# Two-layer modulated transformer with retention, forgetting attention and top-two expert routing

A Trainium2 kernel in Tile, and a series of changes to it. Each change is traced through the code, then its result is given.

The kernel runs a retention layer with a feed-forward block, then a forgetting-attention layer, then a mixture of eight experts with two chosen per token, and a final norm. Weights arrive through `Stream`: `nc.sync` loads raw tiles into a ring, and each item without a `use` is split into a high and a low F32R part, so that its matmuls run in three passes into PSUM banks of the tags "mm" and "at". Side work such as `gather`, `turn` and `scatter` is written as generators, and `tick`, called once in each `stream.half`, advances every generator on `side` by one step. For an expert, `gather` selects up to 128 tokens by a one-hot matrix, `down` accumulates the output in two banks, and `scatter` adds it back to `htok`; `overflow` handles any tokens past 128. Tile derives the semaphores from the tile accesses, and a tag's slot count decides how many of its tiles can be live together.

## The inputs

The reference program's inputs, by name, type and shape:

~~~text
x: float32 [1, 256, 1024]
c: float32 [1, 1024]
ada_w: float32 [2, 1024, 6144]
ada_b: float32 [2, 6144]
norm_g: float32 [2, 2, 1024]
ret_w_in: float32 [1, 1024, 6144]
ret_w_o: float32 [1, 2048, 1024]
kv_ada_w: float32 [1024, 2048]
kv_ada_b: float32 [2048]
kv_norm_g: float32 [1024]
fox_w_kv: float32 [1024, 2048]
fox_w_f: float32 [1024, 16]
fox_b_f: float32 [16]
fox_w_qg: float32 [1, 1024, 2048]
fox_w_o: float32 [1, 1024, 1024]
ffn_w_gate: float32 [1, 1024, 2816]
ffn_w_up: float32 [1, 1024, 2816]
ffn_w_down: float32 [1, 2816, 1024]
router_w: float32 [1, 1024, 8]
router_b: float32 [1, 8]
moe_w_gate: float32 [1, 8, 1024, 3584]
moe_w_up: float32 [1, 8, 1024, 3584]
moe_w_down: float32 [1, 8, 3584, 1024]
final_ada_w: float32 [1024, 2048]
final_ada_b: float32 [2048]
final_norm_g: float32 [1024]
~~~

## The kernel

This version passes the check below. Parts that the changes do not touch are left out, as marked.

~~~python
from contextlib import ExitStack
from functools import partial
import numpy as np
import concourse.bass as bass
import concourse.tile as tile
from concourse import mybir
from concourse._compat import with_exitstack
F32 = mybir.dt.float32
F32R = mybir.dt.float32r
I32 = mybir.dt.int32
AF = mybir.ActivationFunctionType
OP = mybir.AluOpType
AX = mybir.AxisListType
PSUM = bass.MemoryType.PSUM
D, S, KT, TT = 1024, 256, 8, 2
EPS = 1e-6
RH, CHUNK = 4, 64
FH = 16
DFF, NE, DFE = 2816, 8, 3584
NEG = -1e30
def constants():
    f = np.float32
# ... lines 23 to 41 left out
def trunk(ctx: ExitStack, tc: tile.TileContext, x, c, ada_w, ada_b, norm_g, ret_w_in, ret_w_o,
# ... lines 43 to 47 left out
    def pool(name, bufs=1, **kw):
        return tc.tile_pool(name=name, bufs=bufs, reuse_waits="tile", **kw)
# ... lines 50 to 52 left out
    BANKS = {"mm": 4, "at": 4}
    def bank(shape, name="pm", tag="mm"):
        return ps.tile(shape, F32, tag=tag, bufs=BANKS[tag], name=name)
    def row_bcast(src, offset, n):
        return bass.AP(tensor=src.tensor, offset=src.offset + offset, ap=[[0, 128], [1, n]])
    def rearr(src, offset, pitch, kt, n):
        return bass.AP(tensor=src.tensor, offset=src.offset + offset,
                       ap=[[pitch, 128], [128 * pitch, kt], [1, n]])
    class Ring:
        def __init__(self, tag, dtype, n):
            self.tag, self.dtype, self.n = tag, dtype, 0
            self.base, self.more, self.phase = [(wp, n)], [], None
        def extend(self, p, n, phase):
            self.more, self.phase, self.n = [(p, n)], phase, 0
        def size(self, phase):
            return sum(k for _, k in self.slots(phase))
        def slots(self, phase):
            return (self.more if phase is not None and phase == self.phase else []) + self.base
        def tile(self, shape, phase=None):
            slots = self.slots(phase)
            i = self.n % sum(k for _, k in slots)
            self.n += 1
            for p, k in slots:
                if i < k:
                    return p.tile(shape, self.dtype, tag=self.tag, bufs=k, name=self.tag)
                i -= k
    NR, NW = 4, 6
    rawr, hir, lor = Ring("raw", F32, NR), Ring("whi", F32R, NW), Ring("wlo", F32R, NW)
    class Stream:
        def __init__(self):
            self.items, self.loaded, self.used, self.h = [], 0, 0, 0
            self.raws, self.made, self.spare = {}, [], 2
        def load(self, upto):
            while self.loaded < min(upto, len(self.items)):
                it = self.items[self.loaded]
                raw = rawr.tile(it["shape"], it.get("phase"))
                nc.sync.dma_start(raw, it["src"])
                self.raws[self.loaded] = raw
                self.loaded += 1
        def step(self, later):
# ... lines 93 to 107 left out
            hi = hir.tile(hs, it["phase"])
            act.copy(hi, part)
            lo = lor.tile(hs, it["phase"])
# ... lines 111 to 115 left out
        def done(self):
            del self.raws[self.used]
            self.used += 1
        def fill(self, spare, steps):
            later = []
            while self.used < len(self.items) and steps > 0:
                it = self.items[self.used]
                if "use" not in it and len(self.made) >= hir.size(it["phase"]) - spare:
                    break
                self.step(later)
                steps -= 1
            return later
        def half(self, steps=3):
            while not self.made:
                self.start()
            w = self.made.pop(0)
            later = self.fill(self.spare, steps)
            tick()
            for f in later:
                f()
            return w
        def start(self):
            later = []
            self.step(later)
            for f in later:
                f()
    stream = Stream()
    side, queue = [], []
    def tick():
        for g in side[::-1]:
            if next(g, "end") == "end":
                side.remove(g)
        if queue:
            g = queue.pop(0)
            if next(g, "end") != "end":
                side.append(g)
    def flush():
        while side or queue:
            tick()
    def split(hi, lo, src):
        act.copy(hi, src)
        vec.tensor_tensor(lo, src, hi.bitcast(F32), op=OP.subtract)
# ... lines 158 to 164 left out
    crow = xp.tile([8, 128], F32, name="crow")
    nc.sync.dma_start(crow, c.rearrange("b (k p) -> (b k) p", p=128))
    cm = keep.tile([128, 904], F32, name="cm")
# ... lines 168 to 170 left out
    xt = xp.tile([128, TT, D], F32, name="xt")
    nc.sync.dma_start(xt, x.rearrange("b (t p) d -> p (b t) d", p=128))
    invd = keep.tile([128, 1], F32, name="invd")
    vec.memset(invd, 1.0 / D)
    epsc = keep.tile([128, 1], F32, name="epsc")
    vec.memset(epsc, EPS)
    csil = keep.tile([128, KT], F32, name="csil")
    vcol = keep.tile([128, 152], F32, name="vcol")
    ng = lambda i: vcol[:, 112 + i * 8:120 + i * 8]
    kvg = vcol[:, 144:152]
    hT = np1.tile([128, KT, S], F32, name="hT")
    wf = keep.tile([128, KT, FH], F32, name="wf")
    bf = keep.tile([128, FH], F32, name="bf")
    rw = keep.tile([128, KT, NE], F32, name="rw")
    rb_ = keep.tile([NE, 1], F32, name="rb_")
    cols, rowp, early_rows = {}, [], []
    def ada_add(acc, raw, kt, kt0=0):
        if kt == kt0:
            vec.tensor_scalar(acc, raw[:, kt % 2, :], csil[:, kt:kt + 1], None, op0=OP.mult)
        else:
            vec.scalar_tensor_tensor(acc, raw[:, kt % 2, :], csil[:, kt:kt + 1], acc, op0=OP.mult, op1=OP.add)
    def ada_acc():
        return np1.tile([128, D], F32, tag="adaacc", bufs=4, name="adaacc")
    def ada_col(acc, key, bias):
# ... lines 195 to 199 left out
        t = keep.tile([128, 8], F32, name=f"ada_{key}")
# ... lines 201 to 206 left out
    def ada_row(acc, key, off, plus, times):
        t = keep.tile([128, D], F32, name=key)
        off_t = rowp[0].tile([128, D], F32, tag="rowb", name="rowb")
# ... lines 210 to 217 left out
        if times is not None:
            g = rowp[0].tile([128, D], F32, tag="rowb", name="rowg")
# ... lines 220 to 225 left out
    def col_sum(m, block, v, start, stop):
        if start and m % 4 == 0:
            pcs.append(bank([128, 4], name="pc", tag="at"))
        mm(pcs[m // 4][:, m % 4:m % 4 + 1], block, v, start=start and m % 4 == 0, stop=stop, skip_group_check=True)
# ... lines 230 to 233 left out
        def use(raw, kt):
            if kt in on_pe:
                for m in range(8):
                    col_sum(m, raw[:, kt % 2, m * 128:(m + 1) * 128], csil[:, kt:kt + 1], kt == on_pe[0], False)
                return
            if name == "sc1" or kt < KT - 2:
                ada_add(acc, raw, kt, 1 if 0 in on_pe else 0)
                return
            sl = slice(kt % 2 * 512, kt % 2 * 512 + 512)
            for k in range(2):
                vec.scalar_tensor_tensor(acc[:, sl], raw[:, k, sl], csil[:, KT - 2 + k:KT - 1 + k], acc[:, sl],
                                         op0=OP.mult, op1=OP.add)
        return [dict(src=rearr(src, off + s * 256 * pitch, pitch, 2, D), shape=[128, 2, D],
                     use=lambda raw, k, s=s: use(raw, 2 * s + k)) for s in range(4)]
    ADA = ("sh1", "sc1", "g1", "sh2", "sc2", "g2")
    def ada_src(l, name):
        i = ADA.index(name)
        return ada_w, l * D * 6 * D + i * D, 6 * D, vcol[:, l * 48 + i * 8:l * 48 + i * 8 + 8]
    kept = []
    def gap():
        if kept:
            g = kept.pop(0)
            next(g)
            next(g)
            queue.append(g)
            queue.extend(kept)
            kept.clear()
# ... lines 261 to 267 left out
                def late():
                    yield
                    yield
                    yield from finish(hold["acc"])
# ... lines 272 to 279 left out
    def ada_cols(l, name, keep_back=False):
        src, off, pitch, bias = ada_src(l, name)
        return ada_items(src, off, pitch, lambda acc: ada_col(acc, f"{name}_{l}", bias), keep_back)
    def kv_cols(i, key, keep_back=False):
        return ada_items(kv_ada_w, i * D, 2 * D,
                         lambda acc: ada_col(acc, key, vcol[:, 96 + i * 8:104 + i * 8]), keep_back)
    def rows(src, off, pitch, key, bias, plus, times):
        return ada_items(src, off, pitch, lambda acc: ada_row(acc, key, bias, plus, times), rows=True)
    def gain(key, g, name):
        t = keep.tile([128, KT], F32, name=name)
        vec.scalar_tensor_tensor(t, cols[key], 1.0, g, op0=OP.add, op1=OP.mult)
        return t
    K8, K4, K2 = ([128, KT, 256], "n"), ([128, 4, 512], "k"), ([128, 2, D], "n")
    def want(src, offset, pitch, kind, phase=None):
        shape, by = kind
        return [dict(src=rearr(src, offset, pitch, shape[1], shape[2]), shape=shape, by=by, phase=phase)]
    def want4(src, offset, pitch, phase=None):
        return sum((want(src, offset + hf * 512 * pitch, pitch, K4, phase) for hf in range(2)), [])
    def mixed(weights, others, lo, hi):
        res, done = [], 0
        for i, w in enumerate(weights):
            res.append(w)
            upto = min(len(others), max(0, -(-len(others) * (i + 1 - lo) // max(1, hi - lo))))
            res += others[done:upto]
            done = max(done, upto)
        return res + others[done:]
    NJ, EJ = DFF // 256, DFE // 512
# ... lines 307 to 346 left out
    def rsqrt(p, v, shape, name):
        iv = p.tile(shape, I32, name=name + "i", tag="rs_i", bufs=2)
        y = p.tile(shape, F32, name=name + "y", tag="rs_y", bufs=2)
        t = p.tile(shape, F32, name=name + "t", tag="rs_t", bufs=2)
# ... lines 351 to 359 left out
    def newton(r, u, v):
        vec.reciprocal(r, v)
        vec.tensor_tensor(u, u, r, op=OP.mult)
        vec.tensor_tensor(u, u, r, op=OP.mult)
        vec.scalar_tensor_tensor(r, u, 1.5, r, op0=OP.add, op1=OP.mult)
    class Norm:
        def __init__(self, p):
            self.p, self.sq, self.n = p, [], 0
            self.st = bank([128, TT], name="st", tag="at")
            self.v = p.tile([128, TT], F32, name="nv")
        def square(self, kt):
            if kt == 0:
                act.activation(self.v[:, 0:1], epsc, AF.Sqrt)
            sq = self.p.tile([128, S], F32, tag="mt", bufs=8, name="sq")
            act.activation(sq, hT[:, kt, :], AF.Square)
            self.sq.append(sq)
        def sum(self, upto=KT):
            while self.n < min(upto, len(self.sq)):
                for t in range(TT):
                    mm(self.st[:, t:t + 1], self.sq[self.n][:, t * 128:(t + 1) * 128], invd,
                       start=(self.n == 0 and t == 0), stop=(self.n == KT - 1), skip_group_check=True)
                self.n += 1
        def finish(self, fillers=(gap, gap)):
# ... lines 383 to 387 left out
            r = p.tile([128, TT], F32, name="nr")
            u = p.tile([128, TT], F32, name="nu")
            vec.tensor_scalar(u, self.st, EPS, -0.5, op0=OP.add, op1=OP.mult)
            newton(r, u, v)
            dg = p.tile([128, TT, 128], F32, name="dg")
# ... lines 393 to 397 left out
        def modulate(self, g, sh, hi, lo=None):
            ts = []
            for kt in range(KT):
                t = self.p.tile([128, S], F32, tag="mt", bufs=8, name="mt")
# ... lines 402 to 411 left out
    def run(gen):
        for _ in gen:
            pass
    PASSES = ((0, 0), (1, 0), (0, 1))
    def proj_b(dst, xs, first=False):
        if first:
            w = [stream.half(), stream.half()]
# ... lines 419 to 430 left out
    def proj_a(dsts, w, xs, kt0, nk, first, last):
        for t, dst in enumerate(dsts):
            for k in range(nk):
                for i, (a, b) in enumerate(PASSES):
                    mm(dst, xs[b][:, kt0 + k, t * 128:t * 128 + 128], w[a][:, k, :],
                       start=(first and k == 0 and i == 0), stop=(last and k == nk - 1 and i == 2))
    def proj_a4(dsts, xs):
        for i in range(4):
            proj_a(dsts, stream.half(), xs, i * 2, 2, i == 0, i == 3)
# ... lines 440 to 455 left out
    def accs():
        return [bank([128, 2, S], name=f"acc{i}") for i in range(4)]
    vrow = xp.tile([128, 2, 128], F32, name="vrow")
# ... lines 459 to 494 left out
    with ExitStack() as st:
        rp = st.enter_context(rpool("rp"))
        ah = rp.tile([128, KT, S], F32R, name="ah")
        al = rp.tile([128, KT, S], F32R, name="al")
        sh = keep.tile([128, KT], F32, name="ada_sh1_0")
# ... lines 500 to 507 left out
        for m in range(8):
            col_sum(m, first["sh1"][:, m * 128:(m + 1) * 128], ones[:, 0:1], False, True)
        for n, pc in enumerate(pcs):
            vec.tensor_tensor(sh[:, n * 4:n * 4 + 4], pc, vcol[:, n * 4:n * 4 + 4], op=OP.add)
            los[n]()
        run(shift)
        rot = rp.tile([128, 2, S], F32, name="rot")
# ... lines 515 to 517 left out
        def rotary(name, first=False):
            pq = bank([128, 2, S], name="pq")
            proj_b(pq, xs, first)
            t1 = rp.tile([128, 2, S], F32, tag="rt1", name="rt1")
            t2 = rp.tile([128, 2, S], F32, tag="rt2", name="rt2")
            q = rp.tile([128, 2, S], F32, tag=name, bufs=2, name=name)
            vec.tensor_tensor(t1, pq, rot[:, None, 0, :].to_broadcast([128, 2, S]), op=OP.mult)
            vec.tensor_tensor(t2, pq, rot[:, None, 1, :].to_broadcast([128, 2, S]), op=OP.mult)
            vec.tensor_tensor(q[:, 0, :], t1[:, 0, :], t2[:, 1, :], op=OP.subtract)
            vec.tensor_tensor(q[:, 1, :], t1[:, 1, :], t2[:, 0, :], op=OP.add)
            return q
        def token_major(name, fn):
            dst = [bank([128, 512], name="pa") for _ in range(TT)]
            proj_a4(dst, xs)
            o = rp.tile([128, TT, 512], F32, tag=name, bufs=2, name=name)
            for t in range(TT):
                act.activation(o[:, t, :], dst[t], fn)
            return o
        def mix(h, q, k, v, sg, dec):
            pst = bank([128, 384], name="pst", tag="at")
            for d in range(2):
                mm(pst[:, 0:256], k[:, d, 0:128], q[:, d, :], start=(d == 0), stop=(d == 1))
            for d in range(2):
                mm(pst[:, 256:384], k[:, d, 128:256], q[:, d, 128:256], start=(d == 0), stop=(d == 1))
            sd = rp.tile([128, 384], F32, tag="sd", bufs=1, name="sd")
            vec.tensor_tensor(sd, pst, dec, op=OP.mult)
            yield
            yield
            po = [bank([128, 512], name="po", tag="at") for _ in range(TT)]
            mm(po[0], sd[:, 0:128], v[:, 0, :], start=True, stop=True)
            mm(po[1], sd[:, 128:256], v[:, 0, :], start=True, stop=False)
            mm(po[1], sd[:, 256:384], v[:, 1, :], start=False, stop=True)
            mv = rp.tile([128, TT, 2], F32, tag="mv", bufs=2, name="mv")
            for t in range(TT):
                bs = rp.tile([128, 6], F32, tag="bs", bufs=2, name="bs")
                vec.bn_stats(bs, po[t])
                vec.bn_aggr(mv[:, t, :], bs)
            var = rp.tile([128, TT], F32, tag="var", bufs=2, name="var")
# ... lines 556 to 564 left out
            zh = rp.tile([128, 4, S], F32R, tag="zh", bufs=3, name="zh")
            zl = rp.tile([128, 4, S], F32R, tag="zl", bufs=3, name="zl")
            zs[h] = (zh, zl)
            for kk in range(0, 4, 2):
                pz = bank([128, 2, S], name="pz", tag="at")
                for j in range(2):
                    for t in range(TT):
                        nc.tensor.transpose(pz[:, j, t * 128:(t + 1) * 128],
                                            sg[:, t, (kk + j) * 128:(kk + j + 1) * 128], ident)
                split(zh[:, kk:kk + 2, :], zl[:, kk:kk + 2, :], pz)
                yield
        for h in range(RH):
# ... lines 577 to 582 left out
            dec = rp.tile([128, 384], F32, tag="dec", bufs=2, name="dec")
# ... lines 584 to 588 left out
        for h in range(RH):
            for kk in range(0, 4, 2):
                last = h == RH - 1 and kk == 2
                if last:
                    flush()
                    norm = Norm(np1)
                zh, zl = zs[h]
                out_acc(acc, (zh[:, kk:kk + 2, :], zl[:, kk:kk + 2, :]), 2, h == 0 and kk == 0, last,
                        cols.get("g1_0"), norm)
        norm.finish()
    with ExitStack() as st:
        fp = st.enter_context(rpool("fp"))
        mh = fp.tile([128, KT, S], F32R, name="mh")
        ml = fp.tile([128, KT, S], F32R, name="ml")
# ... lines 603 to 606 left out
        for j in range(NJ + 1):
            if j < NJ:
                pg = bank([128, 2, S], name="pg", tag="at")
                proj_b(pg, xs, j == 0)
                hd = fp.tile([128, 2, S], F32, tag="hd", bufs=2, name="hd")
                act.activation(hd, pg, AF.Silu)
                pu = bank([128, 2, S], name="pu", tag="at")
                proj_b(pu, xs)
                vec.tensor_tensor(hd, pu, hd, op=OP.mult)
                hh = fp.tile([128, 2, S], F32R, tag="hh", bufs=2, name="hh")
                hl = fp.tile([128, 2, S], F32R, tag="hl", bufs=2, name="hl")
                split(hh, hl, hd)
                hid.append((hh, hl))
            if j:
                last = j == NJ
# ... lines 622 to 626 left out
    with ExitStack() as st:
        xp2 = st.enter_context(rpool("xp2"))
        kh = xp2.tile([128, KT, S], F32R, tag="kh", name="kh")
        kl = xp2.tile([128, KT, S], F32R, tag="kl", name="kl")
        qh = xp2.tile([128, KT, S], F32R, name="qh")
        ql = xp2.tile([128, KT, S], F32R, name="ql")
        rowp.append(xp2)
        side += early_rows
        Gk, Gq = gain("kvsc", kvg, "Gkv"), gain("sc1_1", ng(2), "G10")
        run(norm.modulate(Gk, cols["kvsh"], kh, kl))
        kv, xs = (kh, kl), (qh, ql)
        S3 = [128, TT, FH]
        Ft = xp2.tile(S3, F32, name="Ft")
        Fh = xp2.tile([FH, 384], F32R, name="Fh")
        Fl = xp2.tile([FH, 384], F32R, name="Fl")
        nsel = xp2.tile([FH, FH], F32R, name="nsel")
        wfh = xp2.tile([128, KT, FH], F32R, name="wfh")
        wfl = xp2.tile([128, KT, FH], F32R, name="wfl")
        def forget():
            pfT = bank([FH, S], name="pfT", tag="at")
            for i, (a, b) in enumerate(PASSES):
                for kt in range(KT):
                    mm(pfT, (wfh, wfl)[a][:, kt, :], kv[b][:, kt, :], start=(i == 0 and kt == 0),
                       stop=(i == 2 and kt == KT - 1))
            fT = xp2.tile([128, S], F32, tag="fz2", bufs=2, name="fT")[0:FH, :]
            act.copy(fT, pfT)
            yield
            yield
            pf = bank(S3, name="pf", tag="at")
            for t in range(TT):
                nc.tensor.transpose(pf[:, t, :], fT[:, t * 128:(t + 1) * 128], ident[0:FH, 0:FH])
            fz, fa, fe, fu, fl, fr = (xp2.tile(S3, F32, name=n) for n in ("fz", "fa", "fe", "fu", "fl", "fr"))
# ... lines 659 to 677 left out
            yield
            pF = bank(S3, name="pF", tag="at")
            mm(pF[:, 0, :], tri, fz[:, 0, :], start=True, stop=True)
            mm(pF[:, 1, :], ones, fz[:, 0, :], start=True, stop=False)
# ... lines 682 to 684 left out
            yield
            pFT = bank([FH, 384], name="pFT", tag="at")
            for i, t in enumerate((0, 0, 1)):
                nc.tensor.transpose(pFT[:, i * 128:(i + 1) * 128], Ft[:, t, :], ident)
            split(Fh, Fl, pFT)
            yield
        def early():
            yield from norm.modulate(Gq, cols["sh1_1"], qh, ql)
        kT = xp2.tile([128, KT, S], F32, name="fkT")
        def keys(j):
            pk = bank([128, 2, S], name="pk")
            proj_b(pk, kv, j == 0)
            act.copy(kT[:, 2 * j:2 * j + 2, :], pk)
        def queries(j):
            pk = bank([128, 2, S], name="pk")
            proj_b(pk, xs)
            q = xp2.tile([128, 2, S], F32, tag="fqT", bufs=2, name="fqT")
            act.activation(q, pk, AF.Copy, scale=0.125)
            return q
        def inverse(sg):
            yield
            for n in range(4):
                part = sg[:, n * 128:(n + 1) * 128]
                vec.tensor_scalar(part, part, 1.0, None, op0=OP.add)
                vec.reciprocal(part, part)
                yield
        def out_gates(j):
            pk = bank([128, 2, S], name="pk")
            proj_b(pk, xs)
            sg = xp2.tile([128, 2, S], F32, tag="fsg", bufs=2, name="fsg")
            act.activation(sg, pk, AF.Exp, scale=-1.0)
            sgs[j] = sg
            side.append(inverse(sg.rearrange("p k n -> p (k n)")))
        def values(n):
            dst = [bank([128, 512], name="pv2") for _ in range(TT)]
            proj_a4(dst, kv)
            for t in range(TT):
                act.copy(vv[:, t, n * 512:(n + 1) * 512], dst[t])
        sgs, os_ = {}, {}
        def head(h, q):
# ... lines 725 to 727 left out
            sel = nsel[:, h:h + 1].to_broadcast([FH, 128])
            pS = bank([128, 384], name="pS", tag="at")
            mm(pS, sel, Fh, start=True, stop=False, skip_group_check=True)
            mm(pS, sel, Fl, start=False, stop=False, skip_group_check=True)
            for t, sl in enumerate((slice(0, 128), slice(128, 384))):
                mm(pS[:, sl], q[b0:b0 + 64, i, t * 128:t * 128 + 128], kT[b0:b0 + 64, kt, 0:t * 128 + 128],
                   start=False, stop=True, skip_group_check=True)
            dm = xp2.tile([128, 384], F32, tag="dm", bufs=4, name="dm")
# ... lines 736 to 739 left out
            mx = xp2.tile([128, 2], F32, tag="mx", bufs=4, name="mx")
            vec.tensor_reduce(mx[:, 0:1], dm[:, 0:128], axis=AX.X, op=OP.max, negate=True)
            vec.tensor_reduce(mx[:, 1:2], dm[:, 128:384], axis=AX.X, op=OP.max, negate=True)
            sm = xp2.tile([128, 2], F32, tag="sm", bufs=4, name="sm")
# ... lines 744 to 749 left out
            yield
            pT = bank([128, 384], name="pT", tag="at")
            for b in range(3):
                nc.tensor.transpose(pT[:, b * 128:(b + 1) * 128], dm[:, b * 128:(b + 1) * 128], ident)
            pts = xp2.tile([128, 384], F32, tag="pts", bufs=2, name="pts")
            act.copy(pts, pT)
            yield
            if h % 2 == 0:
                os_[h // 2] = bank([128, S], name="oT", tag="at")
            oT = os_[h // 2]
            vs = slice(h * 64, h * 64 + 64)
# ... lines 761 to 763 left out
            if h % 2:
                z = xp2.tile([128, S], F32, tag="fz2", bufs=2, name="fz2")
                vec.tensor_tensor(z, oT, sgs[j][:, i, :], op=OP.mult)
                act.copy(fzh[:, h // 2, :], z)
                yield
                vec.tensor_tensor(fzl[:, h // 2, :], z, fzh[:, h // 2, :].bitcast(F32), op=OP.subtract)
            yield
        side.append(early())
        keys(0)
        split(wfh, wfl, wf)
        keys(1)
        keys(2)
        side.append(forget())
        keys(3)
        vv = xp2.tile([128, TT, D], F32, name="vv")
        values(0)
        values(1)
        fzh = xp2.tile([128, KT, S], F32R, tag="kh", name="fzh")
        fzl = xp2.tile([128, KT, S], F32R, tag="kl", name="fzl")
# ... lines 783 to 787 left out
        for j in range(4):
            if j == 3:
                flush()
                norm = Norm(np1)
            out_acc(acc, (fzh[:, 2 * j:2 * j + 2, :], fzl[:, 2 * j:2 * j + 2, :]), 2, j == 0, j == 3,
                    cols.get("g1_1"), norm)
    mo = ctx.enter_context(rpool("mo"))
    wp2 = ctx.enter_context(rpool("wp2"))
    rawr.extend(wp2, 4, "moe")
    mth = mo.tile([128, TT, D], F32R, name="mth")
    mtl = mo.tile([128, TT, D], F32R, name="mtl")
    htok = mo.tile([128, TT, D], F32, name="htok")
    gates = mo.tile([128, TT, NE], F32, name="gates")
    posm = mo.tile([128, TT, NE], F32, name="posm")
    flag = mo.tile([128, 1], I32, name="flag")
    stream.load(stream.used + rawr.size("moe"))
    with ExitStack() as st:
        rt = st.enter_context(rpool("rt"))
        strir, onesr = (rt.tile([128, 128], F32R, name=n) for n in ("strir", "onesr"))
        act.copy(strir, stri)
        act.copy(onesr, ones)
        phts = []
        def turn_h(t):
            for n in range(2):
                pm = bank([128, 4, 128], name="pht")
                for k in range(4):
                    nc.tensor.transpose(pm[:, k, :], hT[:, n * 4 + k, t * 128:(t + 1) * 128], ident)
                phts.append((htok[:, t, n * 512:(n + 1) * 512], pm.rearrange("p k n -> p (k n)")))
        norm.finish([partial(turn_h, 0), partial(turn_h, 1)])
        for dst, src in phts[:2]:
            act.copy(dst, src)
        m32 = rt.tile([128, KT, S], F32, name="m32")
        run(norm.modulate(gain("sc2_1", ng(3), "G11"), cols["sh2_1"], m32))
        for dst, src in phts[2:]:
            act.copy(dst, src)
        pl = bank([NE, S], name="pl", tag="at")
        for kt in range(KT):
            mm(pl, rw[:, kt, :], m32[:, kt, :], start=(kt == 0), stop=(kt == KT - 1))
        for f in stream.fill(0, 1):
            f()
        lgT = rt.tile([NE, S], F32, name="lgT")
        act.activation(lgT, pl, AF.Identity, bias=rb_)
        pms = []
        for t in range(TT):
            for n in range(2):
# ... lines 833 to 835 left out
                pm = pm.rearrange("p k n -> p (k n)")
                sl = slice(n * 512, (n + 1) * 512)
                act.copy(mth[:, t, sl], pm)
                pms.append((mtl[:, t, sl], pm, mth[:, t, sl].bitcast(F32)))
        sh3 = [128, TT, NE]
        b8 = lambda a: a[:, :, None].to_broadcast(sh3)
        lg = bank(sh3, name="lg", tag="at")
        for t in range(TT):
            nc.tensor.transpose(lg[:, t, :], lgT[:, t * 128:(t + 1) * 128], ident[0:NE, 0:NE])
        prb = prio[:, None, :].to_broadcast(sh3)
        def top(src, name):
            m = mo.tile([128, TT], F32, name=name + "m")
            vec.tensor_reduce(m, src, axis=AX.X, op=OP.max)
            eq = rt.tile(sh3, F32, name=name + "e")
            vec.tensor_tensor(eq, src, b8(m), op=OP.is_equal)
            vec.tensor_tensor(eq, eq, prb, op=OP.mult)
            pm_ = rt.tile([128, TT], F32, name=name + "p")
            vec.tensor_reduce(pm_, eq, axis=AX.X, op=OP.max)
            oh = mo.tile(sh3, F32, name=name + "o")
            vec.tensor_tensor(oh, eq, b8(pm_), op=OP.is_equal)
            return m, oh
        m1, oh1 = top(lg, "t1")
        lg2 = rt.tile(sh3, F32, name="lg2")
        vec.scalar_tensor_tensor(lg2, oh1, -3e38, lg, op0=OP.mult, op1=OP.add)
        m2, oh2 = top(lg2, "t2")
        sel = rt.tile(sh3, F32R, name="sel")
        vec.tensor_tensor(sel, oh1, oh2, op=OP.add)
        for o, pm, hi in pms[:2]:
            vec.tensor_tensor(o, pm, hi, op=OP.subtract)
        pc = bank([128, 3, NE], name="pcum", tag="at")
        mm(pc[:, 0, :], strir, sel[:, 0, :], start=True, stop=True)
        mm(pc[:, 1, :], onesr, sel[:, 0, :], start=True, stop=False)
        mm(pc[:, 1, :], strir, sel[:, 1, :], start=False, stop=True)
        mm(pc[:, 2, :], onesr, sel[:, 0, :], start=True, stop=False)
        mm(pc[:, 2, :], onesr, sel[:, 1, :], start=False, stop=True)
        vec.scalar_tensor_tensor(posm, pc[:, 0:2, :], 1.0, sel.bitcast(F32), op0=OP.add, op1=OP.mult)
        vec.tensor_scalar(posm, posm, -1.0, None, op0=OP.add)
        P0 = mo.tile([128, TT, 2, 128], F32R, tag="P", name="P")
        for i in range(2):
            for t in range(TT):
                vec.tensor_scalar(P0[:, t, i, :], iota, posm[:, t, i:i + 1], None, op0=OP.is_equal)
        for o, pm, hi in pms[2:]:
            vec.tensor_tensor(o, pm, hi, op=OP.subtract)
        for f in stream.fill(0, 4):
            f()
        cmax = rt.tile([128, 1], F32, name="cmax")
        vec.tensor_reduce(cmax, pc[:, 2, :], axis=AX.X, op=OP.max)
        vec.tensor_scalar(cmax, cmax, 128.0, None, op0=OP.is_gt)
        vec.tensor_copy(flag, cmax)
    def weigh():
        e2, g1 = (mo.tile([128, TT], F32, name=n) for n in ("e2", "g1"))
        vec.tensor_tensor(e2, m2, m1, op=OP.subtract)
        yield
        act.activation(e2, e2, AF.Exp)
        yield
        vec.tensor_scalar(g1, e2, 1.0, None, op0=OP.add)
        vec.reciprocal(g1, g1)
        vec.tensor_tensor(e2, e2, g1, op=OP.mult)
        t8 = mo.tile(sh3, F32, name="t8")
        vec.tensor_tensor(t8, oh2, b8(e2), op=OP.mult)
        vec.tensor_tensor(gates, oh1, b8(g1), op=OP.mult)
        vec.tensor_tensor(gates, gates, t8, op=OP.add)
        yield
    p1.close()
    g2row = cols["g2row"]
    with ExitStack() as st:
        ep = st.enter_context(pool("ep"))
        idr = ep.tile([128, 128], F32R, name="idr")
        act.copy(idr, ident)
        ex = {}
        def gather(e, P=None):
            pair = (e, e + 1)
            if P is None:
                P = mo.tile([128, TT, 2, 128], F32R, tag="P", name="P")
                for i in range(2):
                    for t in range(TT):
                        vec.tensor_scalar(P[:, t, i, :], iota, posm[:, t, e + i:e + i + 1], None, op0=OP.is_equal)
                yield
            xes = [[ep.tile([128, KT, 128], F32R, tag=nm, bufs=3, name=nm) for nm in ("xeh", "xel")] for _ in pair]
            for i in range(2):
                ex[e + i] = {"x": xes[i]}
            for hl, src in enumerate((mth, mtl)):
                for n in range(4):
                    px = bank([128, 2, 2, 128], name="pxe", tag="at")
                    for k in range(2):
                        kt = n * 2 + k
                        for t in range(TT):
                            mm(px[:, k], src[:, t, kt * 128:(kt + 1) * 128], P[:, t],
                               start=(t == 0), stop=(t == 1))
                    for i in range(2):
                        act.copy(xes[i][hl][:, n * 2:n * 2 + 2, :], px[:, :, i, :])
                    yield
            if e == 0:
                yield from weigh()
            for i in range(2):
                pPT = bank([128, S], name="pPT", tag="at")
                for t in range(TT):
                    mm(pPT[:, t * 128:(t + 1) * 128], P[:, t, i, :], idr, start=True, stop=True)
                PT = ex[e + i]["PT"] = ep.tile([128, S], F32R, tag="PT", bufs=3, name="PT")
                act.copy(PT, pPT)
                yield
        def turn(e, j, hd, res):
            yield
            pT = bank([128, 4, 128], name="pTe", tag="at")
            for k in range(4):
                nc.tensor.transpose(pT[:, k, :], hd[:, k * 128:(k + 1) * 128], ident)
            hh = ep.tile([128, 4, 128], F32R, tag="ehh", bufs=2, name="ehh")
            hl = ep.tile([128, 4, 128], F32R, tag="ehl", bufs=2, name="ehl")
            split(hh, hl, pT)
            res += [hh, hl]
        yd = []
        def down(e, j, res):
            if j == 0:
                yd[:] = [bank([128, 512], name="yd", tag="at") for _ in range(2)]
            for hf in range(2):
                for n in range(2):
                    w = stream.half()
                    proj_a([yd[n]], w, res, hf * 2, 2, j == 0 and hf == 0, j == EJ - 1 and hf == 1)
            if j < EJ - 1:
                return
            yh = ep.tile([128, D], F32R, tag="yh", name="yh")
            yl = ep.tile([128, D], F32R, tag="yl", name="yl")
            ys = []
            for n in range(2):
                y = ep.tile([128, 512], F32, tag="y", bufs=2, name="y")
                vec.tensor_tensor(y, yd[n], g2row[:, n * 512:(n + 1) * 512], op=OP.mult)
                ys.append(y)
            for n, y in enumerate(ys):
                split(yh[:, n * 512:(n + 1) * 512], yl[:, n * 512:(n + 1) * 512], y)
            side.append(scatter(e, yh, yl))
        def scatter(e, yh, yl):
            PT = ex[e]["PT"]
            yield
            for n in range(2):
                sl = slice(n * 512, (n + 1) * 512)
                for t in range(TT):
                    yield
                    pz = bank([128, 512], name="psc", tag="at")
                    mm(pz, PT[:, t * 128:(t + 1) * 128], yh[:, sl], start=True, stop=False)
                    mm(pz, PT[:, t * 128:(t + 1) * 128], yl[:, sl], start=False, stop=True)
                    vec.scalar_tensor_tensor(htok[:, t, sl], pz, gates[:, t, e:e + 1], htok[:, t, sl],
                                             op0=OP.mult, op1=OP.add)
        g0 = gather(0, P0)
        for _ in range(8):
            next(g0)
        side.append(g0)
        todo = None
        for e in range(NE):
            for j in range(EJ):
                if j == EJ - 3 and e % 2 and e < NE - 1:
                    side.append(gather(e + 1))
                pgu = []
                last = e == NE - 1 and j == EJ - 1
                if last:
                    stream.spare = 5
                for _ in range(2):
                    pd = bank([128, 512], name="pgu")
                    proj_a4([pd], ex[e]["x"])
                    pgu.append(pd)
                    if len(pgu) == 1:
                        hd = ep.tile([128, 512], F32, tag="ehd", bufs=2, name="ehd")
# ... lines 997 to 999 left out
                if last:
                    side.append(turn(e, j, hd, res))
                if todo:
                    down(*todo)
                if not last:
                    side.append(turn(e, j, hd, res))
                todo = (e, j, res)
        flush()
# ... lines 1008 to 1011 left out
    with tc.If(rv > 0):
        overflow(tc, pool, bank, rawr, ident, iota, posm, gates, mth, mtl, htok, g2row, pick,
                 moe_w_gate, moe_w_up, moe_w_down)
    with ExitStack() as st:
        fn = st.enter_context(pool("fn"))
        ss, v, r, u = (fn.tile([128, TT], F32, name=n) for n in ("fss", "fv", "fr", "fu"))
        act.activation(v[:, 0:1], epsc, AF.Sqrt)
        os = []
        for t in range(TT):
            sq = fn.tile([128, D], F32, tag="fsq", bufs=2, name="fsq")
            act.activation(sq, htok[:, t, :], AF.Square, accum_out=ss[:, t:t + 1])
            o = fn.tile([128, D], F32, tag="fo", bufs=2, name="fo")
            vec.tensor_tensor(o, htok[:, t, :], cols["fscale"], op=OP.mult)
            os.append(o)
        act.activation(v, ss, AF.Sqrt, bias=epsc, scale=1.0 / D)
        vec.tensor_scalar(u, ss, -0.5 / D, -0.5 * EPS, op0=OP.mult, op1=OP.add)
        newton(r, u, v)
        for t, o in enumerate(os):
            for n in range(2):
                sl = slice(n * 512, (n + 1) * 512)
                vec.scalar_tensor_tensor(o[:, sl], o[:, sl], r[:, t:t + 1], cols["fshift"][:, sl],
                                         op0=OP.mult, op1=OP.add)
                nc.sync.dma_start(out[0, t * 128:(t + 1) * 128, sl], o[:, sl])
def overflow(tc, pool, bank, rawr, ident, iota, posm, gates, mth, mtl, htok, g2row, pick,
             moe_w_gate, moe_w_up, moe_w_down):
    nc = tc.nc
    mm, vec, act = nc.tensor.matmul, nc.vector, nc.scalar
    with ExitStack() as st:
        op = st.enter_context(pool("ov"))
        with tc.For_i(0, NE, 1) as e:
            pk = op.tile([128, NE], F32, name="o_pk")
            nc.sync.dma_start(pk, pick[bass.ds(e, 1), :, :].rearrange("o p e -> p (o e)"))
            pe = op.tile([128, TT], F32, name="o_pe")
            ge = op.tile([128, TT], F32, name="o_ge")
            sc = op.tile([128, TT, NE], F32, name="o_sc")
            for src, dst in ((posm, pe), (gates, ge)):
                vec.tensor_tensor(sc, src, pk[:, None, :].to_broadcast([128, TT, NE]), op=OP.mult)
                vec.tensor_reduce(dst, sc, axis=AX.X, op=OP.add)
            vec.tensor_scalar(pe, pe, -128.0, None, op0=OP.add)
            P = op.tile([128, TT, 128], F32, name="o_P")
            for t in range(TT):
                vec.tensor_scalar(P[:, t, :], iota, pe[:, t:t + 1], None, op0=OP.is_equal)
            pg = bank([128, 8], name="o_pg")
            for t in range(TT):
                mm(pg[:, 0:1], P[:, t, :], ge[:, t:t + 1], start=(t == 0), stop=(t == 1))
            gs = op.tile([128, 1], F32, name="o_gs")
            vec.tensor_copy(gs, pg[:, 0:1])
            PT = op.tile([128, S], F32, name="o_PT")
            pp = bank([128, S], name="o_pp")
            for t in range(TT):
                nc.tensor.transpose(pp[:, t * 128:(t + 1) * 128], P[:, t, :], ident)
            vec.tensor_copy(PT, pp)
            xe = op.tile([128, KT, 128], F32, name="o_xe")
            for n in range(2):
                px = bank([128, 4, 128], name="o_px")
                for k in range(4):
                    kt = n * 4 + k
                    i = 0
                    for t in range(TT):
                        for src in (mth, mtl):
                            mm(px[:, k, :], src[:, t, kt * 128:(kt + 1) * 128].bitcast(F32), P[:, t, :],
                               start=(i == 0), stop=(i == 3))
                            i += 1
                vec.tensor_copy(xe[:, n * 4:n * 4 + 4, :], px)
            y = op.tile([128, D], F32, name="o_y")
            vec.memset(y, 0.0)
            for j in range(DFE // 512):
                pgu = []
                for w_ in (moe_w_gate, moe_w_up):
                    pd = bank([128, 512], name="o_pd")
                    for hf in range(2):
                        w = rawr.tile([128, 4, 512])
# ... lines 1084 to 1086 left out
                        for k in range(4):
                            mm(pd, xe[:, hf * 4 + k, :], w[:, k, :], start=(hf == 0 and k == 0),
                               stop=(hf == 1 and k == 3))
                    pgu.append(pd)
                sg = op.tile([128, 512], F32, name="o_sg")
# ... lines 1092 to 1096 left out
                hT = op.tile([128, 4, 128], F32, name="o_hT")
                vec.tensor_copy(hT, pT)
                pd = [bank([128, 512], name="o_py") for _ in range(2)]
                for hf in range(2):
                    w = rawr.tile([128, 2, D])
                    nc.sync.dma_start(w, moe_w_down[0, bass.ds(e, 1), j * 512 + hf * 256:j * 512 + hf * 256 + 256, :]
                                      .rearrange("o (k p) n -> p (o k) n", p=128))
                    for n in range(2):
                        for k in range(2):
                            mm(pd[n], hT[:, hf * 2 + k, :], w[:, k, n * 512:(n + 1) * 512],
                               start=(hf == 0 and k == 0), stop=(hf == 1 and k == 1))
                for n in range(2):
                    sl = slice(n * 512, (n + 1) * 512)
                    vec.tensor_tensor(y[:, sl], y[:, sl], pd[n], op=OP.add)
            vec.scalar_tensor_tensor(y, y, gs, g2row, op0=OP.mult, op1=OP.mult)
            for n in range(2):
                sl = slice(n * 512, (n + 1) * 512)
                for t in range(TT):
                    pz = bank([128, 512], name="o_pz")
                    mm(pz, PT[:, t * 128:(t + 1) * 128], y[:, sl], start=True, stop=True)
                    vec.tensor_tensor(htok[:, t, sl], htok[:, t, sl], pz, op=OP.add)
_INS = ["x", "c", "ada_w", "ada_b", "norm_g", "ret_w_in", "ret_w_o", "kv_ada_w", "kv_ada_b",
        "kv_norm_g", "fox_w_kv", "fox_w_f", "fox_b_f", "fox_w_qg", "fox_w_o", "ffn_w_gate",
        "ffn_w_up", "ffn_w_down", "router_w", "router_b", "moe_w_gate", "moe_w_up", "moe_w_down",
        "final_ada_w", "final_ada_b", "final_norm_g"]
def kernel(**inputs):
# ... lines 1123 to 1129 left out
    for name, a in data.items():
        a = np.ascontiguousarray(a)
        arrays[f"in_{name}_dram"] = a
        args.append(nc.dram_tensor(f"in_{name}_dram", a.shape, mybir.dt.from_np(a.dtype),
                                   kind="ExternalInput").ap())
    args.append(nc.dram_tensor("out_0_dram", (1, S, D), F32, kind="ExternalOutput").ap())
# ... lines 1136 to 1140 left out
~~~

## The check

Each version is built for the chip and then run in the instruction-level simulator with its race detector on. The run must end, and the outputs must be finite and agree with the reference within bounds. A version can fail by a data race (a PSUM bank conflict among them), a semaphore race, a deadlock, NaN or inf, wrong values, a read of memory that it has not written, or a refusal by the build. The simulator fills memory that was never written with NaN and refuses most reads of bytes that still belong to an earlier tile. Tile gives a tile its slot at its first write; tiles of one tag take their slots in the order in which the code first writes them, while other ready work may be reordered; a deadlock over slots is found when the kernel is built.

## Change 1, to the kernel above

~~~diff
--- before.py
+++ after.py
@@ -793,7 +793,7 @@
                     cols.get("g1_1"), norm)
     mo = ctx.enter_context(rpool("mo"))
     wp2 = ctx.enter_context(rpool("wp2"))
-    rawr.extend(wp2, 4, "moe")
+    rawr.extend(wp2, 5, "moe")
     mth = mo.tile([128, TT, D], F32R, name="mth")
     mtl = mo.tile([128, TT, D], F32R, name="mtl")
     htok = mo.tile([128, TT, D], F32, name="htok")
@@ -870,10 +870,9 @@
         mm(pc[:, 2, :], onesr, sel[:, 1, :], start=False, stop=True)
         vec.scalar_tensor_tensor(posm, pc[:, 0:2, :], 1.0, sel.bitcast(F32), op0=OP.add, op1=OP.mult)
         vec.tensor_scalar(posm, posm, -1.0, None, op0=OP.add)
-        P0 = mo.tile([128, TT, 2, 128], F32R, tag="P", name="P")
-        for i in range(2):
-            for t in range(TT):
-                vec.tensor_scalar(P0[:, t, i, :], iota, posm[:, t, i:i + 1], None, op0=OP.is_equal)
+        P0 = mo.tile([128, TT, 128], F32R, name="P0")
+        for t in range(TT):
+            vec.tensor_scalar(P0[:, t, :], iota, posm[:, t, 0:1], None, op0=OP.is_equal)
         for o, pm, hi in pms[2:]:
             vec.tensor_tensor(o, pm, hi, op=OP.subtract)
         for f in stream.fill(0, 4):
@@ -900,40 +899,48 @@
     g2row = cols["g2row"]
     with ExitStack() as st:
         ep = st.enter_context(pool("ep"))
+        gh = ep.tile([128, TT, NE], F32R, name="gh")
+        gl = ep.tile([128, TT, NE], F32R, name="gl")
         idr = ep.tile([128, 128], F32R, name="idr")
         act.copy(idr, ident)
         ex = {}
         def gather(e, P=None):
-            pair = (e, e + 1)
             if P is None:
-                P = mo.tile([128, TT, 2, 128], F32R, tag="P", name="P")
-                for i in range(2):
-                    for t in range(TT):
-                        vec.tensor_scalar(P[:, t, i, :], iota, posm[:, t, e + i:e + i + 1], None, op0=OP.is_equal)
+                P = ep.tile([128, TT, 128], F32R, tag="P", bufs=1, name="P")
+                for t in range(TT):
+                    vec.tensor_scalar(P[:, t, :], iota, posm[:, t, e:e + 1], None, op0=OP.is_equal)
                 yield
-            xes = [[ep.tile([128, KT, 128], F32R, tag=nm, bufs=3, name=nm) for nm in ("xeh", "xel")] for _ in pair]
-            for i in range(2):
-                ex[e + i] = {"x": xes[i]}
-            for hl, src in enumerate((mth, mtl)):
-                for n in range(4):
-                    px = bank([128, 2, 2, 128], name="pxe", tag="at")
-                    for k in range(2):
-                        kt = n * 2 + k
+            xe = [ep.tile([128, KT, 128], F32R, tag=nm, bufs=2, name=nm) for nm in ("xeh", "xel")]
+            ex[e] = d = {"x": xe}
+            for i, (src, dst) in enumerate(zip((mth, mtl), xe)):
+                for n in range(2):
+                    px = bank([128, 4, 128], name="pxe", tag="at")
+                    for k in range(4):
+                        kt = n * 4 + k
                         for t in range(TT):
-                            mm(px[:, k], src[:, t, kt * 128:(kt + 1) * 128], P[:, t],
+                            mm(px[:, k, :], src[:, t, kt * 128:(kt + 1) * 128], P[:, t, :],
                                start=(t == 0), stop=(t == 1))
-                    for i in range(2):
-                        act.copy(xes[i][hl][:, n * 2:n * 2 + 2, :], px[:, :, i, :])
+                    act.copy(dst[:, n * 4:n * 4 + 4, :], px)
                     yield
             if e == 0:
                 yield from weigh()
-            for i in range(2):
-                pPT = bank([128, S], name="pPT", tag="at")
-                for t in range(TT):
-                    mm(pPT[:, t * 128:(t + 1) * 128], P[:, t, i, :], idr, start=True, stop=True)
-                PT = ex[e + i]["PT"] = ep.tile([128, S], F32R, tag="PT", bufs=3, name="PT")
-                act.copy(PT, pPT)
+                split(gh, gl, gates)
                 yield
+            pPT = bank([128, S], name="pPT", tag="at")
+            for t in range(TT):
+                mm(pPT[:, t * 128:(t + 1) * 128], P[:, t, :], idr, start=True, stop=True)
+            d["PT"] = ep.tile([128, S], F32R, tag="PT", bufs=2, name="PT")
+            act.copy(d["PT"], pPT)
+            yield
+            pg = bank([128, 2, NE], name="pgs", tag="at")
+            i = 0
+            for t in range(TT):
+                for g in (gh, gl):
+                    mm(pg[:, 0, :], P[:, t, :], g[:, t, :], start=(i == 0), stop=(i == 3))
+                    i += 1
+            d["gs"] = ep.tile([128, 1], F32, tag="gs", bufs=2, name="gs")
+            vec.tensor_copy(d["gs"], pg[:, 0, e:e + 1])
+            yield
         def turn(e, j, hd, res):
             yield
             pT = bank([128, 4, 128], name="pTe", tag="at")
@@ -958,14 +965,13 @@
             ys = []
             for n in range(2):
                 y = ep.tile([128, 512], F32, tag="y", bufs=2, name="y")
-                vec.tensor_tensor(y, yd[n], g2row[:, n * 512:(n + 1) * 512], op=OP.mult)
+                vec.scalar_tensor_tensor(y, yd[n], ex[e]["gs"], g2row[:, n * 512:(n + 1) * 512],
+                                         op0=OP.mult, op1=OP.mult)
                 ys.append(y)
             for n, y in enumerate(ys):
                 split(yh[:, n * 512:(n + 1) * 512], yl[:, n * 512:(n + 1) * 512], y)
-            side.append(scatter(e, yh, yl))
-        def scatter(e, yh, yl):
-            PT = ex[e]["PT"]
-            yield
+            side.append(scatter(ex[e]["PT"], yh, yl))
+        def scatter(PT, yh, yl):
             for n in range(2):
                 sl = slice(n * 512, (n + 1) * 512)
                 for t in range(TT):
@@ -973,16 +979,15 @@
                     pz = bank([128, 512], name="psc", tag="at")
                     mm(pz, PT[:, t * 128:(t + 1) * 128], yh[:, sl], start=True, stop=False)
                     mm(pz, PT[:, t * 128:(t + 1) * 128], yl[:, sl], start=False, stop=True)
-                    vec.scalar_tensor_tensor(htok[:, t, sl], pz, gates[:, t, e:e + 1], htok[:, t, sl],
-                                             op0=OP.mult, op1=OP.add)
+                    vec.tensor_tensor(htok[:, t, sl], htok[:, t, sl], pz, op=OP.add)
         g0 = gather(0, P0)
-        for _ in range(8):
+        for _ in range(4):
             next(g0)
         side.append(g0)
         todo = None
         for e in range(NE):
             for j in range(EJ):
-                if j == EJ - 3 and e % 2 and e < NE - 1:
+                if j == EJ - 2 and e < NE - 1:
                     side.append(gather(e + 1))
                 pgu = []
                 last = e == NE - 1 and j == EJ - 1
~~~

The change gathers one expert at a time instead of a pair, applies the gate to `y` through a gathered column `gs` instead of in `scatter`, and gives the "moe" raw ring a fifth extra slot. Two things are to be checked: whether `wp2` with five raw slots fits in SBUF beside the pools open with it, and whether `gather` writes each expert's `xe`, `PT` and `gs` before their readers are issued.

A raw slot holds 8,192 bytes a partition, so `wp2` grows to 40,960. While `rt` is open, the printed tiles of `mo`, `wp2` and `rt` come to 25,956 + 40,960 + 10,516 = 77,432 bytes. `xp2`, also from `rpool` and closed before `mo` opens, needed at least 77,824 with its `rowb`. While `ep` is open, `P0` saves 1,024 and the third slots of `xeh`, `xel` and `PT` save 9,216, while `P`, `gh`, `gl` and `gs` add 1,160. With the 8,192 of the new slot the sum falls by 888, so both phases fit.

Each `half` ticks once, and a `j` has eight halves in `proj_a4` and, once `todo` is set, four in `down`. `gather(e + 1)` joins `side` at `j` 5 of 0 to 6, so it gets 24 ticks and needs eight. Four `next(g0)` calls run the four `px` groups of expert 0. Its `PT` and `gs` are first needed at expert 1. Tiles of expert e + 2 start at `j` 5 of e + 1, after `down` and `scatter` of e, so two slots suffice.

Verdict: it passes the check.

Result: the version passed the check.

## Change 2, to the kernel above

~~~diff
--- before.py
+++ after.py
@@ -870,7 +870,7 @@
         mm(pc[:, 2, :], onesr, sel[:, 1, :], start=False, stop=True)
         vec.scalar_tensor_tensor(posm, pc[:, 0:2, :], 1.0, sel.bitcast(F32), op0=OP.add, op1=OP.mult)
         vec.tensor_scalar(posm, posm, -1.0, None, op0=OP.add)
-        P0 = mo.tile([128, TT, 2, 128], F32R, tag="P", name="P")
+        P0 = mo.tile([128, TT, 2, 128], F32R, name="P0")
         for i in range(2):
             for t in range(TT):
                 vec.tensor_scalar(P0[:, t, i, :], iota, posm[:, t, i:i + 1], None, op0=OP.is_equal)
@@ -957,7 +957,7 @@
             yl = ep.tile([128, D], F32R, tag="yl", name="yl")
             ys = []
             for n in range(2):
-                y = ep.tile([128, 512], F32, tag="y", bufs=2, name="y")
+                y = ep.tile([128, 512], F32, tag="y", bufs=1, name="y")
                 vec.tensor_tensor(y, yd[n], g2row[:, n * 512:(n + 1) * 512], op=OP.mult)
                 ys.append(y)
             for n, y in enumerate(ys):
~~~

The change gives `P0` a tag of its own in `mo`, apart from the later `P` tiles, and lowers the `y` tiles in `down` from two slots to one. Two things are to be checked: whether `mo` with separate slots for `P0` and `P` fits in SBUF, and whether the second `y` can get its slot at its first write, given where the first `y` is last read.

`P0` now has a tag from its own name, so `mo` holds one slot for `P0` and one for `P`, each 2 × 2 × 128 × 4 = 2,048 bytes a partition. `y` gives up 2,048 bytes in `ep`, so the sum while `ep` is open is unchanged. While `rt` is open, `mo`, `wp2` and `rt` come to 29,028 + 32,768 + 10,516 = 72,312 bytes; the closed `xp2` needed 77,824. The pools fit.

In `down` at the last `j`, the first loop writes both `y` tiles and appends them to `ys`; only the second loop calls `split`. The first `y` takes the one slot at its first write. Its last reader is `vec.tensor_tensor(lo, src, hi.bitcast(F32), op=OP.subtract)`. The second `vec.tensor_tensor(y, yd[n], ...)` stands before that subtract on the same engine, and the kernel's `tc.manual_schedule()`, open around this code, keeps each engine's instructions in code order.

The second write waits for the slot, the slot for the subtract, and, with the engine's code order kept, the subtract for the write ahead of it. Two tiles are live and one slot exists, so the build cannot proceed.

Verdict: it deadlocks.

Result: the version deadlocked.

~~~text
DeadlockException: Deadlock detected!
Tile y_7948 (needed by I-7949, InstTensorTensor from kernel.py::961) is waiting for a slot of tag 'y' (without tag= or offset=, a tile's tag is its name) of pool 'ep' (bufs=1); all of that tag's slots are held by y_7946.
Tile raw_7986 (needed by I-7987, InstDMACopy from kernel.py::89) is waiting for a slot of tag 'raw' (without tag= or offset=, a tile's tag is its name) of pool 'wp' (bufs=4); all of that tag's slots are held by raw_7776, raw_7799, raw_7830, raw_7855.
If the tiles on a line above must be live at the same time, raise bufs= for their tag or give some of them another tag.
  line 1136, in kernel: with _tile.TileContext(nc) as tc:
~~~

## Change 3, on top of change 1

~~~diff
--- before.py
+++ after.py
@@ -979,9 +979,10 @@
                     pz = bank([128, 512], name="psc", tag="at")
                     mm(pz, PT[:, t * 128:(t + 1) * 128], yh[:, sl], start=True, stop=False)
                     mm(pz, PT[:, t * 128:(t + 1) * 128], yl[:, sl], start=False, stop=True)
-                    vec.tensor_tensor(htok[:, t, sl], htok[:, t, sl], pz, op=OP.add)
+                    vec.scalar_tensor_tensor(htok[:, t, sl], pz, gates[:, t, e:e + 1], htok[:, t, sl],
+                                             op0=OP.mult, op1=OP.add)
         g0 = gather(0, P0)
-        for _ in range(4):
+        for _ in range(8):
             next(g0)
         side.append(g0)
         todo = None
~~~

The change makes `scatter` multiply `pz` by a column of `gates` while adding it to `htok`, and advances `g0` eight steps instead of four before it joins `side`. Two things are to be checked: whether each expert's contribution to `htok` carries its gate exactly once, counting `gs` in `down`, and whether the `e` that `scatter` reads is the expert that `yh` and `yl` belong to.

`pg` is `P` applied to `gh` and `gl`, the two parts of `gates`, and `gs` is its column e. `down` multiplies `yd[n]` by `ex[e]["gs"]`, so `yh` and `yl` already carry the gate. The new line in `scatter` multiplies `pz` by a column of `gates` again, so a second factor enters. The eight `next(g0)` calls run four `px` groups, three steps of `weigh` and the `split`. `gather(0, P0)` has ten yields, so they are harmless.

`scatter(PT, yh, yl)` has no parameter `e`. The name is the loop variable of `for e in range(NE)`, read when the generator steps. `todo` makes `down` finish expert 0 at `j` 0 of expert 1, and the five steps of `scatter` fall in the twelve ticks of `j` 1, where `e` is 1.

Expert 0's rows are thus scaled by `gates[:, t, 1]`, which `weigh` leaves at 0 unless the token also chose expert 1. Its contribution vanishes for every token that did not choose expert 1, and the rest carries a product of two gates. The same instruction holds both faults, and `htok` is wrong.

Verdict: it gives wrong values.

Result: the version gave wrong values.

~~~text
output 0 (1, 256, 1024): relative error 6.245e-01 (under 2e-2 is asked for); farthest at (0, 148, 356): 17.87420654296875 for -289.20361328125
~~~

## Change 4, on top of change 1

~~~diff
--- before.py
+++ after.py
@@ -970,8 +970,10 @@
                 ys.append(y)
             for n, y in enumerate(ys):
                 split(yh[:, n * 512:(n + 1) * 512], yl[:, n * 512:(n + 1) * 512], y)
-            side.append(scatter(ex[e]["PT"], yh, yl))
-        def scatter(PT, yh, yl):
+            side.append(scatter(e, yh, yl))
+        def scatter(e, yh, yl):
+            PT = ex[e]["PT"]
+            yield
             for n in range(2):
                 sl = slice(n * 512, (n + 1) * 512)
                 for t in range(TT):
~~~

The change passes `e` to `scatter`, which now looks up `PT` in `ex[e]` at its first step and yields once more before its loop. Two things are to be checked: whether `ex[e]["PT"]` is still that expert's tile, with its slot not yet reused, through the last `scatter` matmul, and whether the later `scatter` steps still precede the next writes of `yh` and `yl` and leave the "at" banks obtainable.

`gather` executes `ex[e] = d` once for each expert and stores `d["PT"]` in it, so the key e names the same tile at any later step; `e` is a parameter of `scatter`. The tag `PT` has two slots. Expert e + 1 takes the other one, and expert e + 2's tile is first written by `gather(e + 2)`, which joins `side` at `j` 5 of expert e + 1. `scatter` for e joins at `j` 0 of that expert and needs six steps. `j` 1 alone has twelve ticks, eight in `proj_a4` and four in `down`, so the last matmul on `PT` comes first.

`yh` and `yl` have one slot each and are next written when `down` finishes expert e + 1, at `j` 0 of expert e + 2, long after those six steps. The two "at" banks of the next `yd` are taken in `down` of `j` 1, after its eight `proj_a4` ticks and so after `scatter` has ended. Each `pz` is written and read with no `yield` between, so no bank is held across steps.

Verdict: it passes the check.

Result: the version passed the check.
